# A change to a kernel

A Trainium2 kernel in Tile. Each change is traced through the code before it is run; then its result is given, and at the end why.

## The inputs

From the reference program:

~~~python
D_MODEL = 1024
BATCH = 1
SEQ = 512
DEPTH = 2
N_MIXERS = 2
EPS = 1e-6
HYENA_ORDER = 2
HYENA_EMB_DIM = 33
HYENA_BANDS = (HYENA_EMB_DIM - 1) // 2
HYENA_FILTER_HIDDEN = 64
HYENA_SHORT_CONV = 3
HYENA_FAST_DECAY_PCT = 0.3
HYENA_SLOW_DECAY_PCT = 1.5
HYENA_DECAY_TARGET = 1e-2
HYENA_N_DIRS = 2
MLA_HEADS = 8
QK_NOPE = 128
QK_ROPE = 64
V_HEAD = 128
Q_LORA = 256
KV_LORA = 128
ROPE_THETA = 10000.0
Q_BLOCK = 128
SOFTMAX_SCALE = 1.0 / math.sqrt(QK_NOPE + QK_ROPE)
N_EXPERTS = 16
EXPERT_FF = 1024
EC_CAPACITY_FACTOR = 2
kernel_name = 'hybrid_hyena_mla_ecmoe_encoder'
~~~

The reference program's inputs, by name, type and shape:

~~~text
x: float32 [1, 512, 1024]
c: float32 [1, 1024]
positions: int32 [1, 512]
ada_w: float32 [2, 1024, 6144]
ada_b: float32 [2, 6144]
norm_mix_g: float32 [2, 1024]
norm_ffn_g: float32 [2, 1024]
hy_w_in: float32 [1, 1024, 3072]
hy_b_in: float32 [1, 3072]
hy_conv_w: float32 [1, 3, 3072]
hy_conv_b: float32 [1, 3072]
hy_f_w1: float32 [1, 33, 64]
hy_f_b1: float32 [1, 64]
hy_f_w2: float32 [1, 64, 64]
hy_f_b2: float32 [1, 64]
hy_f_w3: float32 [1, 64, 2048]
hy_f_freq: float32 [1, 64]
hy_f_bias: float32 [1, 1, 1024]
hy_w_out: float32 [1, 1024, 1024]
hy_b_out: float32 [1, 1024]
mla_w_in: float32 [1, 1024, 448]
mla_q_norm_g: float32 [1, 256]
mla_w_qb: float32 [1, 256, 1536]
mla_kv_norm_g: float32 [1, 128]
mla_w_kvb: float32 [1, 128, 2048]
mla_w_out: float32 [1, 1024, 1024]
moe_w_router: float32 [2, 1024, 16]
moe_w_gate: float32 [2, 16, 1024, 1024]
moe_w_up: float32 [2, 16, 1024, 1024]
moe_w_down: float32 [2, 16, 1024, 1024]
final_norm_g: float32 [1024]
~~~

## The kernel

This version passes the check below. Parts that the changes do not touch are left out, as marked.

~~~python
import math
from contextlib import ExitStack
import concourse.bass as bass
import concourse.tile as tile
from concourse import mybir
from concourse.masks import make_identity
FT = mybir.dt.float32
FR = mybir.dt.float32r
BF16 = mybir.dt.bfloat16
I32 = mybir.dt.int32
U32 = mybir.dt.uint32
AF = mybir.ActivationFunctionType
OP = mybir.AluOpType
AX = mybir.AxisListType
P = 128
D = 1024
T = 512
NC = T // P
KD = D // P
HL = 512
EPS = 1e-6
NE = 16
CAP = 64
FF = 1024
HEADS = 8
SM_SCALE = 1.0 / math.sqrt(192.0)
TWO_PI = 2.0 * math.pi
MAGIC = 12582912.0
PI_A = 6.28125
PI_B = TWO_PI - PI_A
def build(tc, ins, out, dbg=None):
    nc = tc.nc
    ctx = ExitStack()
    with ctx:
        _build(ctx, tc, nc, ins, out, dbg)
def _build(ctx, tc, nc, I, out, dbg):
    V, S, G, TE = nc.vector, nc.scalar, nc.gpsimd, nc.tensor
    per = ctx.enter_context(tc.tile_pool(name="per", bufs=1))
    big = ctx.enter_context(tc.tile_pool(name="big", bufs=17))
    med = ctx.enter_context(tc.tile_pool(name="med", bufs=4))
    t2p = ctx.enter_context(tc.tile_pool(name="t2p", bufs=13))
    sm = ctx.enter_context(tc.tile_pool(name="sm", bufs=1))
    psp = ctx.enter_context(tc.tile_pool(name="psp", bufs=8, space=bass.MemoryType.PSUM))
    def slot(shape, name, dt=FT):
        return big.tile(shape, dt, name=name, tag="S")
    def t2(name, shape=None, dt=FT):
        return t2p.tile(shape or [P, HL], dt, name=name, tag="t2")
    def t4(shape, name):
        return med.tile(shape, FT, name=name, tag="t4")
    def bank(name="bk"):
        return psp.tile([P, HL], FT, name=name, tag="bk")
    def tap(name, ap):
        if dbg and name in dbg:
            nc.sync.dma_start(dbg[name], ap)
    def dram(name):
        return I[name]
    TT = V.tensor_tensor
    load = nc.sync.dma_start
    def split(hi, lo, src):
        S.copy(hi, src)
        TT(lo, src, hi.bitcast(FT), op=OP.subtract)
    def mm3(ps, terms):
        n = len(terms)
        for i, (ah, al, bh, bl) in enumerate(terms):
            TE.matmul(ps, ah, bh, start=(i == 0), stop=False)
            TE.matmul(ps, ah, bl, start=False, stop=False)
            TE.matmul(ps, al, bh, start=False, stop=(i == n - 1))
    def dview(name):
        return dram(name)[0].rearrange("(p o) -> p o", o=1)
    zf = t2("zf")
    load(zf[0:33, :], dram("k_zf"))
    wf = sm.tile([64, 3, 64], FT, name="wf")
    load(wf[0:33, 0, :], dram("hy_f_w1")[0])
    fb = sm.tile([P, 3], FT, name="fb")
# ... lines 75 to 94 left out
    def ada_load(l, g, k):
        w_v = dram("ada_w")[l].rearrange("(k p) n -> p k n", p=P)
        w = slot([P, 2048], "ada_w")
        load(w, w_v[:, k, g * 2048:(g + 1) * 2048])
        ada_q.append((l, g, k, w))
    dl = slot([P, D], "dl")
    load(dl, dram("k_delta").rearrange("(o n) -> o n", o=1).to_broadcast([P, D]))
    tq = sm.tile([P, 4], FT, name="tq")
    load(tq, dram("k_tq"))
    ada_load(0, 0, 0)
    fbias = per.tile([P, D], FT, name="fbias", tag="gbc")
    load(fbias[0:1], dram("hy_f_bias")[0])
    x_sb = per.tile([P, NC, D], FT, name="x_sb")
# ... lines 108 to 111 left out
    pos_i = sm.tile([4, P], I32, name="pos_i")
# ... lines 113 to 122 left out
    wrs = per.tile([P, 2, KD, NE], FT, name="wrs")
    ivf = sm.tile([P, 32], FT, name="ivf")
    Cm, Sm, IC, IS = (dft[:, i] for i in range(4))
    def late_loads():
        load(dft[:, 2:4], dram("k_dft")[2:4].rearrange("s r q m -> q s r m"))
        for l in range(2):
            load(wrs[:, l], dram("moe_w_router")[l].rearrange("(k p) e -> p k e", p=P))
        load(ivf, dram("k_invf").rearrange("(o n) -> o n", o=1).to_broadcast([P, 32]))
    ident = per.tile([P, P], FT, name="ident")
    make_identity(nc, ident)
    half = per.tile([P, NC], FT, name="half")
    V.memset(half, -0.5)
    iota1 = per.tile([P, CAP], FT, name="iota1")
    G.iota(iota1, pattern=[[1, CAP]], base=1, channel_multiplier=0, allow_small_or_imprecise_dtypes=True)
    ones = per.tile([P, P], FT, name="ones")
    V.memset(ones, 1.0)
    ones_b = per.tile([P, P], BF16, name="ones_b")
    V.memset(ones_b, 1.0)
    tri0 = t2("tri0", [P, P])
    G.iota(tri0, pattern=[[1, P]], base=0, channel_multiplier=-1, allow_small_or_imprecise_dtypes=True)
    tri_b = per.tile([P, P], BF16, name="tri_b")
    V.tensor_scalar(tri_b, tri0, 0.0, None, op0=OP.is_ge)
    sel16 = per.tile([P, NE], FT, name="sel16")
# ... lines 146 to 148 left out
    cols1 = per.tile([P, 120], FT, name="cols1")
    cols2 = per.tile([P, 43], FT, name="cols2")
    ab = per.tile([P, 96], FT, name="ab")
    pos_c = per.tile([P, NC], FT, name="pos_c")
# ... lines 153 to 157 left out
    gq = cols2[:, 40:42]
    gkv = cols2[:, 42:43]
    csr = per.tile([P, KD, 32], FT, name="csr")
    mods = {}
    def ada_step():
        l, g, k, w = ada_q.pop(0)
        if k == 0:
            ada_acc[l, g] = bank("ada")
        acc = ada_acc[l, g]
        for j in range(4):
            TE.matmul(acc[32 * j:32 * j + 32, :], csr[:, k, :], w[:, j * HL:(j + 1) * HL],
                      start=(k == 0), stop=(k == KD - 1))
        if k == KD - 1:
            row = t2("adarow")
            S.copy(row, acc)
            return lambda: ada_cols(l, g, row)
        return None
    def ada_cols(l, g, row):
        pt = bank("adat")
        for i in range(4):
            TE.transpose(pt[:, i * P:(i + 1) * P], row[:, i * P:(i + 1) * P], ident)
        col = per.tile([P, 4, 4], FT, name=f"mod{l}{g}")
        o = l * 48 + g * 16
        V.tensor_add(col, pt.rearrange("p (i j x) -> p j i x", i=4, x=32)[:, :, :, 0],
                     ab[:, o:o + 16].rearrange("p (j i) -> p j i", i=4))
        mods[l, g] = col.rearrange("p j i -> p (j i)")
    def bcast_cols(col8):
        dst = per.tile([P, D], FT, name="gbc", tag="gbc")
        for h in range(2):
            pb = bank("bc")
            for i in range(4):
                k = h * 4 + i
                dg = sm.tile([P, P], FT, name="dgp", tag="dgp", bufs=2)
                V.tensor_scalar(dg, ident, col8[:, k:k + 1], None, op0=OP.mult)
                TE.matmul(pb[:, i * P:(i + 1) * P], ones, dg, start=True, stop=True)
            S.copy(dst[:, h * HL:(h + 1) * HL], pb)
        return dst
    def scale_cols(col8, g, name):
        a = per.tile([P, KD], FT, name=name)
        V.scalar_tensor_tensor(a, col8, 1.0, g, op0=OP.add, op1=OP.mult)
        return a
    def rstd_of(src, n, width, name, late=False):
        ss = sm.tile([P, n], FT, name=name + "_ss")
        for c in range(n):
            scr = t2("scr").bitcast(BF16)
            S.activation(scr[:, 0:width], src(c), AF.Square, accum_out=ss[:, c:c + 1])
        def fin():
            r = sm.tile([P, n], FT, name=name + "_r")
            V.tensor_scalar(r, ss, 1.0 / width, EPS, op0=OP.mult, op1=OP.add)
            G.tensor_tensor(r, r, half[:, 0:n], op=OP.pow)
            return r
        return fin if late else fin()
    def diags(r, n):
        dg = t2("dg", [P, 4, P])
        for c in range(n):
            V.tensor_scalar(dg[:, c, :], ident, r[:, c:c + 1], None, op0=OP.mult)
        return dg
    def normed(r):
        xh = [slot([P, 2, D], "xh") for _ in range(2)]
        for c in range(NC):
            S.activation(xh[c // 2][:, c % 2, :], x_sb[:, c, :], AF.Copy, scale=r[:, c:c + 1])
        return xh
    def normed_T(xh):
        xT = [slot([P, 4, T], "xhT") for _ in range(2)]
        for k in range(KD):
            pt = bank("hmt")
            for c in range(NC):
                TE.transpose(pt[:, c * P:(c + 1) * P], xh[c // 2][:, c % 2, k * P:(k + 1) * P], ident)
            (V.tensor_copy if k % 2 else S.copy)(xT[k // 4][:, k % 4, :], pt)
        return xT
    def modulated(xT, A, B):
        hi = [slot([P, 4, T], "hmh", FR) for _ in range(2)]
        lo = [slot([P, 4, T], "hml", FR) for _ in range(2)]
        for k in range(KD):
            x_, h_, l_ = (t[k // 4][:, k % 4, :] for t in (xT, hi, lo))
            S.activation(h_, x_, AF.Identity, scale=A[:, k:k + 1], bias=B[:, k:k + 1])
            full = t2("hmf")
            (G if k in (3, 6) else V).tensor_scalar(full, x_, A[:, k:k + 1], B[:, k:k + 1], op0=OP.mult, op1=OP.add)
            if k:
                TT(*prev, op=OP.subtract)
            prev = (l_, full, h_.bitcast(FT))
        TT(*prev, op=OP.subtract)
        return lambda k: (hi[k // 4][:, k % 4, :], lo[k // 4][:, k % 4, :])
    def reduce_angle(dst, a, shift):
# ... lines 242 to 253 left out
    def f_layer(lhsT, rhs, i, n, dst):
        pb = bank("f")
        TE.matmul(pb[0:n, :], lhsT, rhs, start=True, stop=True)
        ang = t2("fang")
        V.tensor_scalar(ang[0:n], pb[0:n, :], fb[0:n, i:i + 1], fb[0:n, 2:3], op0=OP.add, op1=OP.mult)
        red = t2("fred")
        reduce_angle(red[0:n], ang[0:n], 0.0)
        S.activation(dst[0:n], red[0:n], AF.Sin)
    region = ExitStack()
    ET = mybir.EngineType
    region.enter_context(tc.manual_schedule(engines={ET.DVE, ET.Activation, ET.PE, ET.Pool}))
    h1 = t2("fh")
    f_layer(wf[0:33, 0, :], zf[0:33, :], 0, 64, h1)
    w3h = slot([P, 2048], "w3h", FR)
    w3l = slot([P, 2048], "w3l", FR)
    for h in range(2):
        s_ = slice(h * D, (h + 1) * D)
        S.copy(w3h[:, s_], w3r[:, s_])
        G.tensor_tensor(w3l[:, s_], w3r[:, s_], w3h[:, s_].bitcast(FT), op=OP.subtract)
    h2 = t2("fh")
    f_layer(wf[:, 1:3, :].rearrange("p a f -> p (a f)"), h1[0:64, :], 1, P, h2)
    b = bank()
    TE.transpose(b[:, 128:171], v2[0:43, :], ident[0:43, 0:43])
    V.tensor_copy(cols2, b[:, 128:171])
    hs = t2("fhs", None, FR)
    S.copy(hs, h2)
    TT(hs[64:128], h2[64:128], hs[64:128].bitcast(FT), op=OP.subtract)
    hfb = [[slot([P, 4, HL], f"hfb{d}{h}") for h in range(2)] for d in range(2)]
    decs = {}
    def decay(r):
        decs[r] = t4([P, D], "dec")
        S.activation(decs[r], dl, AF.Exp, scale=tq[:, r:r + 1])
    for r in (0, 2, 1, 3):
        decay(r)
    for r in (0, 2, 1, 3):
        for h in range(2):
            sl = slice(h * HL, (h + 1) * HL)
            pair = []
            for d in range(2):
                pb = bank("f3")
                ws_ = slice(d * D + h * HL, d * D + (h + 1) * HL)
                TE.matmul(pb, hs[:, r * P:(r + 1) * P], w3h[:, ws_], start=True, stop=False)
                TE.matmul(pb, hs[:, r * P:(r + 1) * P], w3l[:, ws_], start=False, stop=True)
                dst = t2("fd") if r % 2 == 0 else hfb[d][h][:, r, :]
                V.tensor_mul(dst, pb, decs[r][:, sl])
# ... lines 299 to 302 left out
            if r % 2 == 0:
                G.tensor_tensor(hfb[0][h][:, r, :], pair[0], pair[1], op=OP.add)
                G.tensor_tensor(hfb[1][h][:, r, :], pair[0], pair[1], op=OP.subtract)
        if r == 2:
            x_rstd = rstd_of(lambda c: x_sb[:, c, :], NC, D, "xn", late=True)
            S.activation(csr, cols2[:, 0:8, None].to_broadcast([P, KD, 32]), AF.Silu)
    r0 = x_rstd()
# ... lines 310 to 318 left out
    w1b = per.tile([P, 24], FT, name="w1b")
    edge = per.tile([P, 24, 2], FT, name="edge")
# ... lines 321 to 326 left out
    NQ = 4
    QW = D // NQ
    def butterflies(b01, b23, dst, eng):
        cp = t2("ecp")
        S.copy(cp, b23)
        sm_, df = t2("bsum", [P, 2, 2, P]), t2("bdif", [P, 2, 2, P])
        TT(sm_.rearrange("p a s n -> p (a s n)"), b01, cp, op=OP.add)
        TT(df.rearrange("p a s n -> p (a s n)"), b01, cp, op=OP.subtract)
        TT(dst[:, 0], sm_[:, 0], sm_[:, 1], op=OP.add)
        TT(dst[:, 1], sm_[:, 0], sm_[:, 1], op=OP.subtract)
        bb, d = df[:, 0], df[:, 1]
        eng(dst[:, 2, 0], bb[:, 0], d[:, 1], op=OP.subtract)
        eng(dst[:, 2, 1], bb[:, 1], d[:, 0], op=OP.add)
        eng(dst[:, 3, 0], bb[:, 0], d[:, 1], op=OP.add)
        eng(dst[:, 3, 1], bb[:, 1], d[:, 0], op=OP.subtract)
    Ks = []
    def filter_chunk(ch, late=False):
        h, o = divmod(ch * P, HL)
        sl = slice(o, o + P)
        if ch % 2 == 0:
            Ks.append(slot([P, 2, 4, 2, P], "K"))
        pbs = [bank("ek") for _ in range(2)]
        for r in range(4):
            rb = (4 - r) % 4
            pc_, ps_ = (pbs[r // 2][:, (r % 2) * 256 + j * P:(r % 2) * 256 + (j + 1) * P] for j in range(2))
            if r % 2 == 0:
                TE.matmul(pc_, Cm[:, r, :], hfb[0][h][:, r, sl], start=True, stop=True)
                TE.matmul(ps_, Sm[:, r, :], hfb[1][h][:, r, sl], start=True, stop=True)
            else:
                TE.matmul(pc_, Cm[:, r, :], hfb[0][h][:, r, sl], start=True, stop=False)
                TE.matmul(pc_, Cm[:, rb, :], hfb[1][h][:, rb, sl], start=False, stop=True)
                TE.matmul(ps_, Sm[:, r, :], hfb[0][h][:, r, sl], start=True, stop=False)
                TE.matmul(ps_, Sn[:, rb, :], hfb[1][h][:, rb, sl], start=False, stop=True)
        tail = lambda K=Ks[-1]: butterflies(pbs[0], pbs[1], K[:, ch % 2], G.tensor_tensor)
        if late:
# ... lines 362 to 369 left out
    PRE = 4
    win_v = dram("hy_w_in")[0].rearrange("(k p) n -> p k n", p=P)
    todo = [(0, g, k) for k in range(KD) for g in (1, 2)] + [(1, 0, k) for k in range(KD)]
    def ada_more(n):
        for _ in range(n):
            if todo:
                ada_load(*todo.pop(0))
    def fill(n):
        for _ in range(n):
            if fins:
                fins.pop(0)()
            if ada_q:
                f = ada_step()
                if f:
                    fins.append(f)
    raws = {}
    order = [(2, 0), (1, 0), (0, 0), (2, 1), (1, 1), (0, 1), (2, 2), (1, 2), (2, 3), (1, 3), (0, 2), (0, 3)]
    def fetch_raw(n):
        while len(raws) < min(n, len(order)):
            o, q = order[len(raws)]
            w = slot([P, KD, QW], "win")
            load(w, win_v[:, :, o * D + q * QW:o * D + (q + 1) * QW])
            raws[o, q] = w
    def split_unit(o, q, i):
        ws = slot([P, 2, KD, P], "wsp", FR)
        src = raws[o, q][:, :, i * P:(i + 1) * P]
        S.copy(ws[:, 0], src)
        G.tensor_tensor(ws[:, 1], src, ws[:, 0].bitcast(FT), op=OP.subtract)
        return ws
    def conv_chunk(ws, cc, dst):
        pb = bank("u")
        mm3(pb, [(ws[:, 0, k], ws[:, 1, k], *hm(k)) for k in range(KD)])
        S.activation(dst, pb, AF.Identity, bias=w1b[:, cc:cc + 1], scale=cw[1][:, cc:cc + 1])
        V.scalar_tensor_tensor(dst[:, 1:T], pb[:, 0:T - 1], cw[0][:, cc:cc + 1], dst[:, 1:T], op0=OP.mult, op1=OP.add)
        V.scalar_tensor_tensor(dst[:, 0:T - 1], pb[:, 1:T], cw[2][:, cc:cc + 1], dst[:, 0:T - 1], op0=OP.mult, op1=OP.add)
        V.tensor_add(dst[:, 0:T:T - 1], dst[:, 0:T:T - 1], edge[:, cc, :])
    def z_T(z):
        pz = bank("pz")
        zv = z.rearrange("p (q r) -> p r q", r=4)
        for r in range(4):
            TE.transpose(pz[:, r * P:(r + 1) * P], zv[:, r, :], ident)
        zt = t2("zt", [P, 4, P])
        S.copy(zt.rearrange("p r n -> p (r n)"), pz)
        return zt
    def z_dft(ch, zt):
        eng = TT if ch >= 7 else G.tensor_tensor
        pbs = [bank("ez") for _ in range(2)]
        for r in range(4):
            for j, M in ((0, Cm), (1, Sm)):
                o = (r % 2) * 256 + j * P
                TE.matmul(pbs[r // 2][:, o:o + P], M[:, r, :], zt[:, r, :], start=True, stop=True)
        Pz = t4([P, 4, 2, P], "Pz")
        butterflies(pbs[0], pbs[1], Pz, TT)
        K = Ks[ch // 2][:, ch % 2]
# ... lines 424 to 427 left out
        TT(md, Pz[:, :, 1], K[:, :, 0], op=OP.mult)
        TT(ma, ma, mb, op=OP.subtract)
        TT(mc, mc, md, op=OP.add)
        for s_, y in ((mb, ma), (md, mc)):
            eng(s_[:, 0::2], y[:, 0::2], y[:, 1::2], op=OP.add)
            eng(s_[:, 1::2], y[:, 0::2], y[:, 1::2], op=OP.subtract)
        Gz = Pz
        for j, s_ in ((0, mb), (1, md)):
            eng(Gz[:, 0, j], s_[:, 0], s_[:, 2], op=OP.add)
            eng(Gz[:, 2, j], s_[:, 0], s_[:, 2], op=OP.subtract)
        eng(Gz[:, 1, 0], mb[:, 1], md[:, 3], op=OP.add)
        eng(Gz[:, 1, 1], md[:, 1], mb[:, 3], op=OP.subtract)
        eng(Gz[:, 3, 0], mb[:, 1], md[:, 3], op=OP.subtract)
        eng(Gz[:, 3, 1], md[:, 1], mb[:, 3], op=OP.add)
        return Gz
    yTs = []
    def inverse(ch, Gz, x0):
        if ch % 2 == 0:
            yTs.append(slot([P, 2, 2, T], "yT", FR))
        py = bank("py")
        for r in range(4):
            for g, M in ((0, IC), (1, IS)):
                TE.matmul(py[:, r * P:(r + 1) * P], Gz[:, r, g], M[:, r, :], start=(g == 0), stop=(g == 1))
        xv = x0.rearrange("p (q r) -> p r q", r=4)
        TT(xv, py.rearrange("p (r q) -> p r q", r=4), xv, op=OP.mult)
        split(yTs[ch // 2][:, ch % 2, 0], yTs[ch // 2][:, ch % 2, 1], x0)
    def add_gated(c, h, pb, g1bc):
        sl = slice(h * HL, (h + 1) * HL)
        tm = t2("tm")
        V.tensor_mul(tm, pb, g1bc[:, sl])
        V.tensor_add(x_sb[:, c, sl], x_sb[:, c, sl], tm)
    class OutProj:
        def __init__(self, w_dram, lhs, lo_eng):
            self.w_v = w_dram.rearrange("(k p) n -> p k n", p=P)
            self.raw, self.ws, self.lhs, self.lo = [], [], lhs, lo_eng
            self.pb = {}
        def fetch(self):
            a = len(self.raw)
            w = slot([P, 2, D], "wo")
            load(w, self.w_v[:, 2 * a:2 * a + 2, :])
            self.raw.append(w)
        def split(self):
            w = self.raw[len(self.ws)]
            h, lo = slot([P, 2, D], "woh", FR), slot([P, 2, D], "wol", FR)
            for i in range(2):
                S.copy(h[:, i], w[:, i])
                (TT if i else self.lo)(lo[:, i], w[:, i], h[:, i].bitcast(FT), op=OP.subtract)
            self.ws.append((h, lo))
        def part(self, c, h, a):
            if (c, h) not in self.pb:
                self.pb[c, h] = bank("po")
            pb = self.pb[c, h]
            wh, wl = self.ws[a]
            cs_, hs_ = slice(c * P, (c + 1) * P), slice(h * HL, (h + 1) * HL)
            for i in range(2):
                k = 2 * a + i
                ah, al = (t[:, cs_] for t in self.lhs(k))
                TE.matmul(pb, ah, wh[:, i, hs_], start=(k == 0), stop=False)
                TE.matmul(pb, ah, wl[:, i, hs_], start=False, stop=False)
                TE.matmul(pb, al, wh[:, i, hs_], start=False, stop=(k == KD - 1))
    CH = [(c, h) for c in range(NC) for h in range(2)]
    class WeightStream:
        def __init__(self, l):
            self.items = [(l, n, e, a) for e in range(NE) for n in ("moe_w_gate", "moe_w_up", "moe_w_down") for a in range(4)]
            self.tiles = []
        def fetch(self, n):
            while len(self.tiles) < min(n, len(self.items)):
                l, name, e, a = self.items[len(self.tiles)]
                src = dram(name)[l, e].rearrange("(k p) n -> p k n", p=P)
                if (e, name) == (NE - 1, "moe_w_down"):
                    w = slot([P, 4, HL], "w")
                    k0 = 4 * (a % 2)
                    load(w, src[:, k0:k0 + 4, (a // 2) * HL:(a // 2 + 1) * HL])
                else:
                    w = slot([P, 2, FF], "w")
                    load(w, src[:, 2 * a:2 * a + 2, :])
                self.tiles.append(w)
        def get(self, e, m):
            self.fetch((e * 3 + m + 1) * 4)
            ts = self.tiles[(e * 3 + m) * 4:(e * 3 + m) * 4 + 4]
            if (e, m) == (NE - 1, 2):
                return lambda k, h: ts[2 * h + k // 4][:, k % 4, :]
            return lambda k, h: ts[k // 2][:, k % 2, h * HL:(h + 1) * HL]
    def moe_prep(l, A2, B2):
        wra = t2("wra", [P, KD, 32])
        V.memset(wra, 0.0)
        TT(wra[:, :, 0:NE], wrs[:, l], A2[:, :, None].to_broadcast([P, KD, NE]), op=OP.mult)
        B2r = t4([P, KD, P], "B2r")
        V.tensor_copy(B2r, B2[:, :, None].to_broadcast([P, KD, P]))
        pbz = bank("rb")
        for k in range(KD):
            TE.matmul(pbz[:, 0:NE], B2r[:, k, :], wrs[:, l, k, :], start=(k == 0), stop=(k == KD - 1))
        rb = sm.tile([P, NE], FT, name="rbias")
        V.tensor_copy(rb, pbz[:, 0:NE])
        return wra, rb
    class Router:
        def __init__(self, l, A2, B2):
            self.l, self.A2, self.B2 = l, A2, B2
            self.wra, self.rb = moe_prep(l, A2, B2)
            self.ss = sm.tile([P, NC, 2], FT, name="xss")
            self.r = sm.tile([P, NC], FT, name="xn_r")
            self.lg = sm.tile([P, NC, NE], FT, name="lgt")
            self.cand, self.sorts = None, []
        def half(self, c, h):
            scr = t2("scr").bitcast(BF16)
            S.activation(scr[:, 0:HL], x_sb[:, c, h * HL:(h + 1) * HL], AF.Square, scale=1.0 / 32.0,
                         accum_out=self.ss[:, c, h:h + 1])
        def chunk(self, c):
            ss, r, lg = self.ss, self.r[:, c:c + 1], self.lg[:, c, :]
            if self.cand is None:
                self.cand = t2("cand")
                self.top = self.cand[0:NE, HL - CAP:HL]
            xT = t4([P, KD, P], "x1T")
            for kh in range(2):
                pt = bank("x1t")
                for i in range(4):
                    k = kh * 4 + i
                    TE.transpose(pt[:, i * P:(i + 1) * P], x_sb[:, c, k * P:(k + 1) * P], ident)
                (V.tensor_copy if kh else S.copy)(xT[:, 4 * kh:4 * kh + 4, :], pt.rearrange("p (i q) -> p i q", i=4))
            V.scalar_tensor_tensor(r, ss[:, c, 0:1], EPS, ss[:, c, 1:2], op0=OP.add, op1=OP.add)
            G.tensor_tensor(r, r, half[:, 0:1], op=OP.pow)
            pl = bank("lg")
            for rr in range(2):
                for j in range(4):
                    TE.matmul(pl[32 * j:32 * j + 32, 0:P], self.wra[:, rr * 4 + j, :], xT[:, rr * 4 + j, :],
                              start=(rr == 0), stop=(rr == 1))
            part = t2("lpart", [P, P])
            V.tensor_copy(part, pl[:, 0:P])
            TE.matmul(pl[:, P:P + NE], part, sel16, start=True, stop=True)
            V.scalar_tensor_tensor(lg, pl[:, P:P + NE], r, self.rb, op0=OP.mult, op1=OP.add)
            mx = sm.tile([P, 3], FT, name="lmx", tag="lmx", bufs=2)
            V.tensor_reduce(out=mx[:, 0:1], in_=lg, op=OP.max, axis=AX.X)
# ... lines 560 to 562 left out
            V.tensor_scalar(lg, lg, mx[:, 2:3], None, op0=OP.mult)
            TE.transpose(pl[0:NE, 2 * P:3 * P], lg, ident)
            o = (0, P, 2 * P + CAP, 0)[c]
            n = CAP if c else 0
            cand = self.cand[0:NE, o:o + n + P]
            V.tensor_copy(cand[:, n:], pl[0:NE, 2 * P:3 * P])
            o = (P, 2 * P + CAP, 0, HL - CAP)[c]
            self.sorts.append((self.cand[0:NE, o:o + CAP], cand))
        def sort(self):
            dst, cand = self.sorts.pop(0)
            for i in range(0, CAP, 8):
                V.max(out=dst[:, i:i + 8], in_=cand)
                if i + 8 < CAP:
                    V.match_replace(out=cand, in_to_replace=dst[:, i:i + 8], in_values=cand, imm_value=-1.0)
    def moe(rt, g2, ws, early, on_half, on_chunk):
        A2, B2, r, lg = rt.A2, rt.B2, rt.r, rt.lg
        pf = bank("pf")
        TE.transpose(pf[:, HL - NE:HL], rt.top[:, CAP - 1:CAP].to_broadcast([NE, P]), ident[0:NE, 0:NE])
        thr = pf[:, None, HL - NE:HL].to_broadcast([P, NC, NE])
        m2 = sm.tile([P, 2, NC, NE], BF16, name="m2")
        TT(m2[:, 0], lg, thr, op=OP.is_gt)
        TT(m2[:, 1], lg, thr, op=OP.is_equal)
        pv = pf[:, 0:2 * NC * NE].rearrange("p (s c e) -> p s c e", s=2, c=NC)
        TE.matmul(pv, tri_b, m2, start=True, stop=False)
        for c in range(1, NC):
            TE.matmul(pv[:, :, c:], ones_b, m2[:, :, 0:NC - c], start=False, stop=False)
        for c in range(NC):
            TE.matmul(pv[:, 1], ones_b, m2[:, 0, c:c + 1].to_broadcast([P, NC, NE]), start=False, stop=(c == NC - 1))
        sv2 = sm.tile([P, 2, NC, NE], FT, name="sv2")
# ... lines 592 to 596 left out
        def hots(dst, pr, f):
            for e in range(2):
                for c in range(NC):
                    V.tensor_scalar(dst[:, c, e, :], iota1, sv[:, c, 2 * pr + e:2 * pr + e + 1], f(c, 2 * pr + e),
                                    op0=OP.is_equal, op1=OP.mult)
            return dst
        def gather_hots(pr):
            return hots(t2("ohT", [P, NC, 2, CAP]), pr, lambda c, e: r[:, c:c + 1])
        def gather(q, ohT):
            pg = bank("pg")
            for c in range(NC):
                for kh in range(2):
                    TE.matmul(pg[64 * kh:64 * kh + 64, :], ohT[:, c, q, :], x_sb[:, c, kh * HL:(kh + 1) * HL],
                              start=(c == 0), stop=(c == NC - 1))
            xg = t2("xg")
            S.copy(xg[:, 0:256], pg[:, 0:256])
            V.tensor_copy(xg[:, 256:512], pg[:, 256:512])
            pt = bank("pgt")
            for i in range(4):
                TE.transpose(pt[:, i * P:(i + 1) * P], xg[:, i * P:(i + 1) * P], ident)
            xs = t2("xs", [P, KD, CAP])
            for i in range(4):
                for kh in range(2):
                    k, o = 4 * kh + i, i * P + 64 * kh
                    if kh:
                        V.tensor_scalar(xs[:, k, :], pt[:, o:o + 64], A2[:, k:k + 1], B2[:, k:k + 1], op0=OP.mult, op1=OP.add)
                    else:
                        S.activation(xs[:, k, :], pt[:, o:o + 64], AF.Identity, bias=B2[:, k:k + 1], scale=A2[:, k:k + 1])
            return xs
        def scatter_hots(pr):
            og = t4([P, NC, 4, CAP], "og")
            last = pr + 1 == NE // 2
            hots(og[:, :, 0:4:2] if last else og[:, :, 0:2], pr, lambda c, e: lg[:, c, e:e + 1])
# ... lines 630 to 635 left out
            for o0 in starts:
                po = bank("oh")
                for c in range(NC):
                    TE.transpose(po[:, c * P:(c + 1) * P], og[:, c, o0:o0 + 2].rearrange("p e s -> p (e s)"), ident)
                o = t2("oh")
                S.copy(o, po)
                oh.append(o)
            return oh
# ... lines 644 to 657 left out
        def hid_T(sg):
            ph = bank("ph")
            for i in range(4):
                TE.transpose(ph[:, i * P:(i + 1) * P], sg[:, i * P:(i + 1) * P], ident)
            hT = t2("hT", [P, 4, 2, CAP])
            S.copy(hT.rearrange("p i f c -> p (i f c)"), ph)
            return hT
        def down(e, q, hT, pye):
            wd = ws.get(e, 2)
            alone = e >= NE - 2
            kd = [(k, dh) for k in range(KD) for dh in range(2)]
            if alone:
                kd.sort(key=lambda t: (t[1], t[0]) if e == NE - 1 else (t[0] // 2, t[1], t[0]))
            for k, dh in kd:
                f, i = divmod(k, 4)
                po = 64 * (k % 2 if alone else q ^ dh)
                TE.matmul(pye[dh][po:po + 64, :], hT[:, i, f, :], wd(k, dh),
                          start=(k < 1 + alone), stop=(k > KD - 2 - alone))
        def scatter(pye, oh, last=None):
# ... lines 677 to 685 left out
            def scaled(dh):
                yes[dh] = t2("ye")
                V.tensor_mul(yes[dh], pye[dh], gb[0][:, dh * HL:(dh + 1) * HL])
            scaled(0)
            if not last:
                scaled(1)
            for c, dh in cd:
                if len(yes) < 2 and c == 2:
                    scaled(1)
                pb = bank("sc")
                TE.matmul(pb, oh[dh][:, c * P:(c + 1) * P], yes[dh], start=True, stop=True)
                sl = slice(dh * HL, (dh + 1) * HL)
                V.tensor_add(dst[c // 2][:, c % 2, sl], src[c // 2][:, c % 2, sl], pb)
                if last:
# ... lines 700 to 702 left out
        for pr in range(NE // 2):
# ... lines 704 to 725 left out
            ss = sm.tile([P, NC, 2], FT, name="xs2", tag="xs2", bufs=2)
            def lastc(c, dh):
                scr = t2("scr").bitcast(BF16)
                S.activation(scr[:, 0:HL], x_sb[:, c, dh * HL:(dh + 1) * HL], AF.Square, scale=1.0 / 32.0,
                             accum_out=ss[:, c, dh:dh + 1])
                if not dh:
                    on_half(c)
                else:
                    r = sm.tile([P, 1], FT, name="xr", tag="xr", bufs=4)
                    V.scalar_tensor_tensor(r, ss[:, c, 0:1], EPS, ss[:, c, 1:2], op0=OP.add, op1=OP.add)
                    G.tensor_tensor(r, r, half[:, 0:1], op=OP.pow)
                    on_chunk(c, r)
# ... lines 738 to 747 left out
    while ada_q:
        f = ada_step()
    t_ = filter_chunk(2, late=True)
    f()
    A1 = scale_cols(mods[0, 0][:, 8:16], gmix[0], "A1")
    t3_ = filter_chunk(3, late=True)
    hm = modulated(xT, A1, mods[0, 0][:, 0:8])
    t_()
# ... lines 756 to 761 left out
    def do_T(ch):
        zts[ch] = z_T(cvs.pop(ch))
    def do_dft(ch):
        Gzs[ch] = z_dft(ch, zts.pop(ch))
    def do_inv(ch):
        inverse(ch, Gzs.pop(ch), x0s.pop(ch))
    for ch in range(PRE, KD):
        tasks.append((ch - PRE, filter_chunk, ch))
    raw_pos = {k: i for i, k in enumerate(order)}
    for u, (o, q, i) in enumerate(units):
# ... lines 772 to 795 left out
        if u == 22:
            op0.split()
    op0.split()
    op0.fetch()
    op0.fetch()
# ... lines 801 to 805 left out
    g1bc = bcast_cols(mods[0, 1][:, 0:8])
    bo = t4([P, D], "bo")
    load(bo, dram("hy_b_out").to_broadcast([P, D]))
    A2 = scale_cols(mods[0, 2][:, 0:8], gffn[0], "A2")
# ... lines 810 to 813 left out
    for _, f, ch in tasks[:-1]:
        f(ch)
    op0.split()
    for c, h in CH[:4]:
        op0.part(c, h, 1)
    tasks[-1][1](tasks[-1][2])
    op0.split()
    V.tensor_mul(bo, bo, g1bc)
    for c in range(NC):
# ... lines 823 to 838 left out
    rt.chunk(NC - 1)
    for _ in range(2):
        rt.sort()
    tap("x1", x_sb)
    m10 = mods[1, 0]
    A1b = scale_cols(m10[:, 8:16], gmix[1], "A1b")
    win_s, wqs, xhs = [], [], []
    rots = []
    todo += [(1, g, k) for g in (1, 2) for k in range(KD)]
    def mla_early():
        stream0.fetch(16 * 12)
        raw = []
        for a in range(2):
            w = slot([P, 4, 448], "mwin")
            load(w, dram("mla_w_in")[0].rearrange("(k p) n -> p k n", p=P)[:, 4 * a:4 * a + 4, :])
            raw.append(w)
        ang = t2("ang", [P, NC, 32])
        for c in range(NC):
            V.tensor_scalar(ang[:, c, :], ivf, pos_c[:, c:c + 1], None, op0=OP.mult)
        angf = ang.rearrange("p c f -> p (c f)")
        rot = t2("rot", [P, 2, NC, 32])
        rots.extend((rot[:, 0], rot[:, 1]))
        for dst, sh in ((rot[:, 0], 0.0), (rot[:, 1], math.pi / 2)):
            df = dst.rearrange("p c f -> p (c f)")
            reduce_angle(df, angf, sh)
            S.activation(df, df, AF.Sin)
        raws.update(enumerate(raw))
    def mla_half(c):
        if c < NC - 1:
            return
        for a in range(2):
            w, h, lo = raws[a], slot([P, 4, 448], "mwh", FR), slot([P, 4, 448], "mwl", FR)
            for i in range(0, 4, 2):
                S.copy(h[:, i:i + 2], w[:, i:i + 2])
                (TT if i else G.tensor_tensor)(lo[:, i:i + 2], w[:, i:i + 2], h[:, i:i + 2].bitcast(FT), op=OP.subtract)
            win_s.append((h, lo))
    def mla_chunk(c, r):
        if c % 2 == 0:
            xhs.append(slot([P, 2, D], "xh"))
        xh = xhs[-1][:, c % 2, :]
        S.activation(xh[:, 0:HL], x_sb[:, c, 0:HL], AF.Copy, scale=r)
        V.tensor_scalar(xh[:, HL:], x_sb[:, c, HL:], r, None, op0=OP.mult)
    moe(rt, mods[0, 2][:, 8:16], stream0, mla_early, mla_half, mla_chunk)
    tap("x2", x_sb)
    sn, co = rots
    ada_more(4)
    wkv = slot([P, 2048], "mwkv")
    load(wkv, dram("mla_w_kvb")[0])
    for a in range(2):
        w = slot([P, 1536], "mwq")
        load(w, dram("mla_w_qb")[0][a * P:(a + 1) * P, :])
        wqs.append(w)
    xT = [slot([P, 4, T], "xhT") for _ in range(2)]
    for c in range(NC):
        for kh in range(2):
            pt = bank("hmt")
            for i in range(4):
                k = 4 * kh + i
                TE.transpose(pt[:, i * P:(i + 1) * P], xhs[c // 2][:, c % 2, k * P:(k + 1) * P], ident)
            (V.tensor_copy if kh else S.copy)(xT[kh][:, :, c * P:(c + 1) * P], pt.rearrange("p (i q) -> p i q", i=4))
    fill(2)
    hm = modulated(xT, A1b, m10[:, 0:8])
    fill(1)
    a_sb = slot([P, NC, 448], "a_sb")
    lat = slot([P, 3, T], "lat")
    vt = [slot([P, 2, D], "vt") for _ in range(2)]
    qps = [slot([P, 4, T], "qps", FR) for _ in range(2)]
    wv_v = wkv.rearrange("p (h s x) -> p h s x", h=8, s=2)[:, :, 1, :]
    kr = t2("kr", [P, NC, 2, 2, 32])
    qds, dgs = {}, {}
    def rope(dst, src, n, c):
        cb_ = co[:, c, None, None, :].to_broadcast([P, n, 2, 32])
        sb_ = sn[:, c, None, None, :].to_broadcast([P, n, 2, 32])
        tc_, ts_ = t2("rc", [P, HL // 64, 2, 32]), t2("rs", [P, HL // 64, 2, 32])
        TT(tc_[:, 0:n], src, cb_, op=OP.mult)
        TT(ts_[:, 0:n], src, sb_, op=OP.mult)
        TT(dst[:, :, 0], tc_[:, 0:n, 0], ts_[:, 0:n, 1], op=OP.subtract)
        TT(dst[:, :, 1], tc_[:, 0:n, 1], ts_[:, 0:n, 0], op=OP.add)
    def a_chunk(c):
        pb = bank("a")
        mm3(pb[:, 0:448], [(*(t[:, c * P:(c + 1) * P] for t in hm(k)), *(t[:, k % 4, :] for t in win_s[k // 4])) for k in range(KD)])
        S.copy(a_sb[:, c, :], pb[:, 0:448])
        st = sm.tile([P, 2], FT, name="lst", tag="lst", bufs=2)
        scr = t2("scr").bitcast(BF16)
        S.activation(scr[:, 0:256], a_sb[:, c, 0:256], AF.Square, scale=1.0 / 16.0, accum_out=st[:, 0:1])
        S.activation(scr[:, 0:128], a_sb[:, c, 256:384], AF.Square, scale=1.0 / 16.0, accum_out=st[:, 1:2])
        V.tensor_scalar(st[:, 0:1], st[:, 0:1], EPS, None, op0=OP.add)
        V.tensor_scalar(st[:, 1:2], st[:, 1:2], 2.0, EPS, op0=OP.mult, op1=OP.add)
        G.tensor_tensor(st, st, half[:, 0:2], op=OP.pow)
        dg = t2("dg", [P, 2, P])
        for i in range(2):
            V.tensor_scalar(dg[:, i, :], ident, st[:, i:i + 1], None, op0=OP.mult)
        dgs[c] = dg
        rope(kr[:, c, 0:1], a_sb[:, c, 384:448].rearrange("p (n s f) -> p n s f", n=1, s=2), 1, c)
        V.tensor_copy(kr[:, c, 1], kr[:, c, 0])
    def lat_chunk(c):
        pt = bank("lat")
        for i in range(3):
            TE.matmul(pt[:, i * P:(i + 1) * P], a_sb[:, c, i * P:(i + 1) * P], dgs[c][:, i // 2, :], start=True, stop=True)
        for i in range(3):
            V.tensor_scalar(lat[:, i, c * P:(c + 1) * P], pt[:, i * P:(i + 1) * P], (gq[:, 0:1], gq[:, 1:2], gkv)[i], None, op0=OP.mult)
    def v_chunk(c):
        for h in range(2):
            pb = bank("v")
            TE.matmul(pb.rearrange("p (h x) -> p h x", x=P), lat[:, 2, c * P:(c + 1) * P], wv_v[:, 4 * h:4 * h + 4, :], start=True, stop=True)
            S.copy(vt[c // 2][:, c % 2, h * HL:(h + 1) * HL], pb)
    def qpe_chunk(c):
        pb = bank("qpe")
        for k in range(2):
            pe_v = wqs[k].rearrange("p (h x) -> p h x", x=192)[:, :, 128:192]
            TE.matmul(pb.rearrange("p (h x) -> p h x", x=64), lat[:, k, c * P:(c + 1) * P], pe_v, start=(k == 0), stop=(k == 1))
        qr = t2("qr", [P, 8, 2, 32])
        rope(qr, pb.rearrange("p (n s f) -> p n s f", s=2, f=32), 8, c)
        qd = t4([P, 8, 2, 64], "qd")
        S.copy(qd, qr.rearrange("p n s f -> p n (s f)")[:, :, None, :].to_broadcast([P, 8, 2, 64]))
        qds[c] = qd
    def qpe_T(c):
        for g in range(2):
            pt = bank("qpt")
            for i in range(4):
                TE.transpose(pt[:, i * P:(i + 1) * P], qds[c][:, 4 * g + i].rearrange("p a f -> p (a f)"), ident)
            dst = qps[g][:, :, c * P:(c + 1) * P]
            pv = pt.rearrange("p (i q) -> p i q", i=4)
            S.copy(dst, pv)
            TT(dst[64:128], pv[64:128], dst[64:128].bitcast(FT), op=OP.subtract)
    a_chunk(0)
    ada_more(2)
    fill(1)
    a_chunk(1)
    junk = sm.tile([P, 1], FT, name="junk")
    S.activation(junk, half[:, 0:1], AF.Exp)
    lat_chunk(0)
    a_chunk(2)
    lat_chunk(1)
    v_chunk(0)
    a_chunk(3)
    lat_chunk(2)
    qpe_chunk(0)
    v_chunk(1)
    qpe_chunk(1)
    lat_chunk(3)
    fill(1)
    v_chunk(2)
    qpe_chunk(2)
    v_chunk(3)
    fill(1)
    qpe_chunk(3)
    def head_qk(hd):
        res = []
        pb = bank("qn")
        for k in range(2):
            TE.matmul(pb, wqs[k][:, hd * 192:hd * 192 + 128], lat[:, k, :], start=(k == 0), stop=(k == 1))
        res.append(pb)
        pb = bank("kn")
        TE.matmul(pb, wkv[:, hd * 256:hd * 256 + 128], lat[:, 2, :], start=True, stop=True)
        res.append(pb)
        out_ = []
        for pb in res:
            h, lo = t2("qkh", None, FR), t2("qkl", None, FR)
            split(h, lo, pb)
            out_ += [h, lo]
        return out_
    hqk = {0: head_qk(0)}
    qpe_T(0)
    qpe_T(1)
    pk = bank("kpe")
    for c in range(NC):
        TE.transpose(pk[:, c * P:(c + 1) * P], kr[:, c].rearrange("p n s f -> p (n s f)"), ident)
    kph, kpl = t2("kph", None, FR), t2("kpl", None, FR)
    split(kph, kpl, pk)
    qpe_T(2)
    qpe_T(3)
    fill(1)
    oT = []
    op1 = OutProj(dram("mla_w_out")[0], lambda k: (oT[k // 2][:, k % 2, 0], oT[k // 2][:, k % 2, 1]), G.tensor_tensor)
    stream1 = WeightStream(1)
    pTs = {}
    LOOK = 2
    def scores(i):
        hd, qc = divmod(i, NC)
        qs = slice(qc * P, (qc + 1) * P)
        qh, ql, kh, kl = hqk[hd]
        pb = bank("s")
        qp = qps[hd // 4][:, hd % 4, qs]
        TE.matmul(pb, qh[:, qs], kh, start=True, stop=False)
        TE.matmul(pb, qh[:, qs], kl, start=False, stop=False)
        TE.matmul(pb, ql[:, qs], kh, start=False, stop=False)
        TE.matmul(pb, qp, kph, start=False, stop=False)
        TE.matmul(pb, qp, kpl, start=False, stop=True)
        st = sm.tile([P, 3], FT, name="st", bufs=4)
        V.tensor_reduce(out=st[:, 0:1], in_=pb, op=OP.max, axis=AX.X)
        V.tensor_scalar(st[:, 0:1], st[:, 0:1], -SM_SCALE, None, op0=OP.mult)
        pe = t2("pe")
        S.activation(pe, pb, AF.Exp, scale=SM_SCALE, bias=st[:, 0:1], accum_out=st[:, 1:2])
        V.reciprocal(st[:, 2:3], st[:, 1:2])
        V.tensor_scalar(pe, pe, st[:, 2:3], None, op0=OP.mult)
        return pe
    def probs_T(i, pe):
        hd, qc = divmod(i, NC)
        if qc == 0:
            pTs[hd] = slot([P, NC, T], "pT")
        pt = bank("pt")
        for kc in range(NC):
            TE.transpose(pt[:, kc * P:(kc + 1) * P], pe[:, kc * P:(kc + 1) * P], ident)
        V.tensor_copy(pTs[hd][:, :, qc * P:(qc + 1) * P], pt.rearrange("p (i q) -> p i q", i=4))
    def values(hd):
        po = bank("o")
        for kc in range(NC):
            TE.matmul(po, vt[kc // 2][:, kc % 2, hd * P:(hd + 1) * P], pTs[hd][:, kc, :], start=(kc == 0), stop=(kc == NC - 1))
        if hd % 2 == 0:
            oT.append(slot([P, 2, 2, T], "oT", FR))
        split(oT[-1][:, hd % 2, 0], oT[-1][:, hd % 2, 1], po)
    pes = {}
    n = HEADS * NC
    for i in range(n + LOOK + 1):
        if i < n:
            if i % NC == 2 and i // NC + 1 < HEADS:
                hqk[i // NC + 1] = head_qk(i // NC + 1)
            ada_more(1)
            fill(1)
            pes[i] = scores(i)
        if i in (18, 27, 29):
            op1.fetch()
        if i in (19, 28, 30):
            op1.split()
        if i == 22:
            m11, m12 = mods[1, 1], mods[1, 2]
            A2b = scale_cols(m12[:, 0:8], gffn[1], "A2b")
            B2b = m11[:, 8:16]
            g1bc = bcast_cols(m11[:, 0:8])
            rt = Router(1, A2b, B2b)
        if i >= n:
            op1.part(*CH[i - n], 0)
        j = i - LOOK
        if 0 <= j < n:
            probs_T(j, pes.pop(j))
        j -= 1
        if j >= 0 and j % NC == NC - 1:
            if j == n - 1:
                for c, h in CH[LOOK + 1:4]:
                    op1.part(c, h, 0)
                for c, h in CH[:4]:
                    op1.part(c, h, 1)
            values(j // NC)
    op1.fetch()
    op1.split()
    for c, h in CH[:4]:
        op1.part(c, h, 2)
    for c, h in CH:
        for a in range(3 if (c, h) in CH[:4] else 0, 4):
            op1.part(c, h, a)
            if c > 1 and (h, a) == (0, 0):
                rt.chunk(c - 1)
                rt.sort()
        add_gated(c, h, op1.pb[c, h], g1bc)
        rt.half(c, h)
        if (c, h) == (1, 0):
            rt.chunk(0)
        if c == 1 and h:
            stream1.fetch(12)
    rt.chunk(NC - 1)
    for _ in range(2):
        rt.sort()
    tap("x3", x_sb)
    fgs = []
    o_v = out[0].rearrange("(c p) d -> p c d", p=P)
    def out_early():
        fg = t4([P, D], "fg")
        load(fg[0:1], dram("final_norm_g").rearrange("(o n) -> o n", o=1))
        for h in range(2):
            sl = slice(h * HL, (h + 1) * HL)
            pb = bank("fg")
            TE.matmul(pb, ones[0:1, :], fg[0:1, sl], start=True, stop=True)
            S.copy(fg[:, sl], pb)
        fgs.append(fg)
    def out_half(c):
        if c < 2:
            G.tensor_tensor(x_sb[:, c, 0:HL], x_sb[:, c, 0:HL], fgs[0][:, 0:HL], op=OP.mult)
    def out_chunk(c, r):
        for h in range(2):
            sl = slice(h * HL, (h + 1) * HL)
            if h == 0 and c < 2:
                S.activation(x_sb[:, c, sl], x_sb[:, c, sl], AF.Copy, scale=r)
            else:
                V.scalar_tensor_tensor(x_sb[:, c, sl], x_sb[:, c, sl], r, fgs[0][:, sl], op0=OP.mult, op1=OP.mult)
            load(o_v[:, c, sl], x_sb[:, c, sl])
    moe(rt, m12[:, 8:16], stream1, out_early, out_half, out_chunk)
def shape_constants():
    import numpy as np
    f32 = np.float32
    L = T
    th = math.pi * (2 * np.arange(P) + 1) / 1024.0
    n = 4 * np.arange(P)[None, :] + np.arange(4)[:, None]
    angle = n[:, :, None] * th[None, None, :]
    fwd_c, fwd_s = np.cos(angle), np.sin(angle)
    inv_c = np.swapaxes(fwd_c, 1, 2) / 512.0
    inv_s = np.swapaxes(fwd_s, 1, 2) / 512.0
    k_dft = np.stack([fwd_c, fwd_s, inv_c, inv_s]).astype(f32)
    t = np.linspace(0.0, 1.0, L, dtype=f32)
    w = f32(2.0 * math.pi) * np.arange(L, dtype=f32) / f32(L)
    f = np.linspace(1e-4, 15.0, 16, dtype=f32)
    a = f[None, :] * w[:, None]
    z = np.concatenate([t[:, None], np.cos(a), -np.sin(a)], axis=-1).astype(f32)
    order = n.reshape(-1)
    k_zf = np.ascontiguousarray(z[order].T)
    lo = math.log(1e-2) / 0.3
    hi = math.log(1e-2) / 1.5
    k_delta = np.abs(np.linspace(lo, hi, D, dtype=f32))
    k_tq = np.ascontiguousarray(-t[n].T)
    k_invf = (f32(10000.0) ** (-np.arange(0, 64, 2, dtype=f32) / f32(64))).astype(f32)
    return {"k_dft": k_dft, "k_zf": k_zf, "k_delta": k_delta, "k_tq": k_tq, "k_invf": k_invf}
_INS = ['x', 'c', 'positions', 'ada_w', 'ada_b', 'norm_mix_g', 'norm_ffn_g', 'hy_w_in', 'hy_b_in', 'hy_conv_w',
# ... lines 1151 to 1153 left out
def kernel(**inputs):
# ... lines 1155 to 1161 left out
    for name, a in data.items():
        arrays[f"in_{name}"] = a
        handles[name] = nc.dram_tensor(f"in_{name}", a.shape, mybir.dt.from_np(a.dtype), kind="ExternalInput").ap()
    o = nc.dram_tensor("out_0", (1, T, D), FT, kind="ExternalOutput").ap()
# ... lines 1166 to 1170 left out
~~~

## The check

Each version is built for the chip and then run in the instruction-level simulator with its race detector on. The run must end, and the outputs must be finite and agree with the reference within bounds. A version can fail by a data race, a semaphore race, a deadlock, NaN or inf, wrong values, a read of memory that it has not written, or a refusal by the build. The simulator fills memory that was never written with NaN and refuses most reads of bytes that still belong to an earlier tile. Tile gives a tile its slot at its first write; tiles of one tag take their slots in the order in which the code first writes them, while other ready work may be reordered; a deadlock over slots is found when the kernel is built. The race detector takes semaphore waits and drains, with what follows from them, as order. Queue order serves between TensorE's matmuls and transposes, except in the row-tile case below; on another engine it does not order a compute instruction's write after an earlier compute instruction's read, whatever the distance. It also counts as data races, when nothing orders them, two engines on one PSUM bank and 32-partition quadrant, reads included; two matmuls from different row tiles of one tiling mode into one bank and quadrant; and two Pool instructions in which different Q7 cores both read or both write the same 16 partitions, the cores being counted from each operand's start partition. A wait on an engine's compute instruction covers its earlier compute instructions. Most reads of SBUF or PSUM bytes last written under another tensor's name are refused, padding included.

## Change 1, to the kernel above

~~~diff
--- before.py
+++ after.py
@@ -901,7 +901,7 @@
     fill(1)
     a_sb = slot([P, NC, 448], "a_sb")
     lat = slot([P, 3, T], "lat")
-    vt = [slot([P, 2, D], "vt") for _ in range(2)]
+    lt = slot([P, 2, NC, P], "lt", FR)
     qps = [slot([P, 4, T], "qps", FR) for _ in range(2)]
     wv_v = wkv.rearrange("p (h s x) -> p h s x", h=8, s=2)[:, :, 1, :]
     kr = t2("kr", [P, NC, 2, 2, 32])
@@ -929,6 +929,9 @@
         for i in range(2):
             V.tensor_scalar(dg[:, i, :], ident, st[:, i:i + 1], None, op0=OP.mult)
         dgs[c] = dg
+        ckv = a_sb[:, c, 256:384]
+        S.activation(lt[:, 0, c], ckv, AF.Copy, scale=st[:, 1:2])
+        V.scalar_tensor_tensor(lt[:, 1, c], ckv, st[:, 1:2], lt[:, 0, c].bitcast(FT), op0=OP.mult, op1=OP.subtract)
         rope(kr[:, c, 0:1], a_sb[:, c, 384:448].rearrange("p (n s f) -> p n s f", n=1, s=2), 1, c)
         V.tensor_copy(kr[:, c, 1], kr[:, c, 0])
     def lat_chunk(c):
@@ -937,11 +940,6 @@
             TE.matmul(pt[:, i * P:(i + 1) * P], a_sb[:, c, i * P:(i + 1) * P], dgs[c][:, i // 2, :], start=True, stop=True)
         for i in range(3):
             V.tensor_scalar(lat[:, i, c * P:(c + 1) * P], pt[:, i * P:(i + 1) * P], (gq[:, 0:1], gq[:, 1:2], gkv)[i], None, op0=OP.mult)
-    def v_chunk(c):
-        for h in range(2):
-            pb = bank("v")
-            TE.matmul(pb.rearrange("p (h x) -> p h x", x=P), lat[:, 2, c * P:(c + 1) * P], wv_v[:, 4 * h:4 * h + 4, :], start=True, stop=True)
-            S.copy(vt[c // 2][:, c % 2, h * HL:(h + 1) * HL], pb)
     def qpe_chunk(c):
         pb = bank("qpe")
         for k in range(2):
@@ -970,17 +968,13 @@
     lat_chunk(0)
     a_chunk(2)
     lat_chunk(1)
-    v_chunk(0)
     a_chunk(3)
     lat_chunk(2)
     qpe_chunk(0)
-    v_chunk(1)
     qpe_chunk(1)
     lat_chunk(3)
     fill(1)
-    v_chunk(2)
     qpe_chunk(2)
-    v_chunk(3)
     fill(1)
     qpe_chunk(3)
     def head_qk(hd):
@@ -1036,15 +1030,19 @@
     def probs_T(i, pe):
         hd, qc = divmod(i, NC)
         if qc == 0:
-            pTs[hd] = slot([P, NC, T], "pT")
+            pTs[hd] = [slot([P, NC, T], "pT", FR) for _ in range(2)]
         pt = bank("pt")
         for kc in range(NC):
             TE.transpose(pt[:, kc * P:(kc + 1) * P], pe[:, kc * P:(kc + 1) * P], ident)
-        V.tensor_copy(pTs[hd][:, :, qc * P:(qc + 1) * P], pt.rearrange("p (i q) -> p i q", i=4))
+        split(*(t[:, :, qc * P:(qc + 1) * P] for t in pTs[hd]), pt.rearrange("p (i q) -> p i q", i=4))
     def values(hd):
+        pl = bank("ol")
+        ph, pw = pTs[hd]
+        mm3(pl, [(lt[:, 0, kc], lt[:, 1, kc], ph[:, kc], pw[:, kc]) for kc in range(NC)])
+        ol = t4([P, HL], "ol")
+        S.activation(ol, pl, AF.Copy, scale=gkv)
         po = bank("o")
-        for kc in range(NC):
-            TE.matmul(po, vt[kc // 2][:, kc % 2, hd * P:(hd + 1) * P], pTs[hd][:, kc, :], start=(kc == 0), stop=(kc == NC - 1))
+        TE.matmul(po, wv_v[:, hd], ol, start=True, stop=True)
         if hd % 2 == 0:
             oT.append(slot([P, 2, 2, T], "oT", FR))
         split(oT[-1][:, hd % 2, 0], oT[-1][:, hd % 2, 1], po)
@@ -1069,10 +1067,7 @@
             rt = Router(1, A2b, B2b)
         if i >= n:
             op1.part(*CH[i - n], 0)
-        j = i - LOOK
-        if 0 <= j < n:
-            probs_T(j, pes.pop(j))
-        j -= 1
+        j = i - LOOK - 1
         if j >= 0 and j % NC == NC - 1:
             if j == n - 1:
                 for c, h in CH[LOOK + 1:4]:
@@ -1080,6 +1075,9 @@
                 for c, h in CH[:4]:
                     op1.part(c, h, 1)
             values(j // NC)
+        j += 1
+        if 0 <= j < n:
+            probs_T(j, pes.pop(j))
     op1.fetch()
     op1.split()
     for c, h in CH[:4]:
~~~

### Trace

1. Hunks in diff order.
   - `vt` (two "S" tiles) becomes `lt`, one "S" tile `[P, 2, NC, P]` of FR, 4096 bytes per partition.
   - `a_chunk` writes `lt[:, 0, c]` on ScalarE and `lt[:, 1, c]` on VectorE, from `a_sb` and `st[:, 1:2]`.
   - `v_chunk` and its four calls go, with their "v" banks.
   - `pTs[hd]` becomes two FR "S" tiles, filled through `split`.
   - `values` gains bank "ol", the t4 tile `ol` and a matmul with `wv_v[:, hd]`.
   - In the loop, `values` now runs before `probs_T`.

2. Does the algebra hold? Before, v[key, x] was the sum over latent of lat[latent, key]·wv[latent, x], with lat = ckv·r·gkv. Now `lt` holds ckv·r with keys on partitions and latent on the free axis. `TE.matmul` computes lhsT.T @ rhs, so `lt[:, 0, kc]` [key, latent] against `ph[:, kc]` [key, q] gives [latent, q] in `pl`. `S.activation(ol, pl, AF.Copy, scale=gkv)` applies gkv per partition, and the partition is latent. `wv_v[:, hd]` is [latent, 128], so `po` is [x, q], the former layout. The reordering of sums is exact apart from rounding.

3. Does `st` hold the inverse RMS when `lt` is written? `G.tensor_tensor(st, st, half[:, 0:2], op=OP.pow)` precedes it. Column 1 is (2·ss/256 + EPS) to the power -0.5, ss/128 in effect, which is the value that the `dg` diagonal takes for i = 2 (`i // 2` = 1). VectorE computes ckv·r − hi with `hi` read through `bitcast(FT)`, so hi + lo restores ckv·r. Tile orders Pool, then ScalarE, then VectorE by the tile accesses. The tag "lst" has 2 buffers and `st` is not needed after its own `a_chunk`; it closes.

4. Are the operands legal? The `lt` operands are in SBUF and start at partition 0; FR outputs have 4 bytes. `ol` reads PSUM on ScalarE, which the Trainium skill's PSUM page allows. In `mm3` all four operands are FR; in the last matmul `wv_v` and `ol` are both FT. Each output is 512 fp32 columns, one bank. The `split` call passes hi and lo as `[P, 4, 128]` views and `pt` rearranged to the same shape. GpSimd touches no PSUM here.

5. Accumulation flags: `mm3` for four terms starts at i = 0 and stops at i = 3 on the third product, 12 matmuls in all. `po` is one matmul with start and stop. Each group has a bank of its own, so no other group's start clears its bits.

6. Could two engines meet on bank `pt`? `S.copy(hi, src)` reads it, then `TT(lo, src, hi.bitcast(FT), ...)` needs that copy's output, so VectorE waits for ScalarE. The transposes complete before either. In `values`, `pl` is read by ScalarE alone, and `po` by the same `split` as before. No pair is left unordered.

7. Loop trips by hand.
   - i = 5: j = 2, no `values`; then `probs_T(3)` completes head 0.
   - i = 6: j = 3, `values(0)`; then `probs_T(4)` first writes the tiles of head 1.
   - i = 22: j = 19, `values(4)`; then `probs_T(20)`.
   - i = 33: `probs_T(31)`.
   - i = 34: j = 31 equals n − 1, the parts of row 1 are issued, then `values(7)`; j = 32 is skipped.
   
   Every score tile is popped once and each head is whole before its `values`.

8. "S" slots, 17, before the loop. After the MoE: `xh` 2, `mwh`/`mwl` 4, ada 4, `wkv` 1, `wqs` 2 = 13; `xhT` makes 15. `xh` goes (13), `fill(2)` leaves 11, `modulated` makes 15, `xhT` goes (13), `fill(1)` leaves 12. `a_chunk(0)` adds `a_sb` and `lt`: 14. `ada_more(2)` gives 16, `fill(1)` 15, `lat` 16. After `a_chunk(3)` eight tiles go. The earlier first write of `lt` fits.

9. "S" slots in the loop. `wkv` now lives until `values(7)`. Base: `wkv`, `wqs` 2, `lat`, `lt`, `qps` 2 = 7; `pT` 2 gives 9, plus one passing ada tile up to i = 9. At i = 19: two `oT`, `wo` and the new split pair give 14. At i = 26 the last `head_qk` releases `wqs` and `lat`. At i = 30: `wkv`, `lt`, `qps` 2, `pT` 2, `oT` 3, six split weights, one `wo` = 16; then `wo` goes and the fourth `oT` comes: 16. `values(6)` reads the pair of head 6 before `probs_T(28)` writes the next pair, so only two are live. The limit of 17 is never reached.

10. Can the new order close a cycle through "t2" (13)? At i = 22 the live tiles are `hqk` 8, `kph`/`kpl` 2 and three `pe`, so `wra` is a fourteenth and needs `pe` 20 to be transposed. Between them in code now stands `values(4)`. It takes banks `pl` and `po`, t4 tile `ol` and no "t2" tile. Its `pT` pair was filled by i = 21, and `oT` has a slot. The `B2r` copy and the `rb` matmuls do not read `wra`. So none of the new resources depends on `wra`, and `probs_T(20)` can release the slot. Whether strict manual order still applies there is on unprinted lines; that order would block the original too, before the altered `values` is reached, so the new block adds no edge to the wait.

11. PSUM banks, 8: at i = 34 the output projection holds four (`CH[:4]`), `pl` and `po` make six. During i = 0 to 9 one ada accumulator is held beside passing banks. At i = 33 two held and one `pt`. This closes.

12. t4, 4 buffers: the four `qd` tiles are read last in `qpe_T(3)`, before the first `ol` at i = 6. At i = 22 `B2r` passes and its readers are the `rb` matmuls. Each `ol` is freed by its single matmul. Later x1T tiles find these free.

13. Are all bytes written first? `lt[:, 0:2, c]` is filled for c = 0..3 by four `a_chunk` calls, full 128 columns. `pTs[hd]` is filled at four `qc` offsets, all kc. `gkv` and `wkv` keep their writers. A search of the printed lines finds no remaining `vt` or `v_chunk`.

14. Precision: three FR products with hi/lo on both sides drop only lo·lo, the scheme that `a_chunk` and the output projections use; the probabilities are normalised to at most 1. The final product is fp32.

15. Forecast: no fault emerges. The riskiest new access is the paired `pT` allocation with `wkv` held longer; it is closed by calling `values(j // NC)` ahead of `probs_T`, which keeps the peak at 16 of 17. The residual doubt is the unprinted scheduling mode around i = 22. The version is expected to pass.

Verdict before the run: it passes the check (chance of passing: 87 in 100).

### Result

The version passed the check.

## Why change 1 passed

A near version deadlocked:

~~~text
DeadlockException: Deadlock detected!
Tile dgp_6316 (needed by I-6317, InstTensorScalarPtr from kernel.py::191) is waiting for a slot of tag 'dgp' (without tag= or offset=, a tile's tag is its name) of pool 'sm' (bufs=2); all of that tag's slots are held by dgp_6310, dgp_6313.
Tile ol_5826 (needed by I-5827, InstActivation from kernel.py::1043) is waiting for a slot of tag 't2' of pool 't2p' (bufs=13); all of that tag's slots are held by kph_5582, kpl_5583, pe_5744, pe_5770, pe_5809, qkh_5659, qkh_5663, qkh_5786, qkh_5790, qkl_5660, qkl_5664, qkl_5787, qkl_5791.
If the tiles on a line above must be live at the same time, raise bufs= for their tag or give some of them another tag.
[cut]
~~~

From that version to this one:

~~~diff
--- before.py
+++ after.py
@@ -1040,5 +1040,5 @@
         ph, pw = pTs[hd]
         mm3(pl, [(lt[:, 0, kc], lt[:, 1, kc], ph[:, kc], pw[:, kc]) for kc in range(NC)])
-        ol = t2("ol")
+        ol = t4([P, HL], "ol")
         S.activation(ol, pl, AF.Copy, scale=gkv)
         po = bank("o")
~~~

At each steady `values` trip the "t2" tag is full. At i = 6, after `hqk[i // NC + 1] = head_qk(i // NC + 1)` and `pes[i] = scores(i)`, it holds eight `qkh`/`qkl` tiles (heads 1 and 2), `kph`, `kpl` and three `pe` (4, 5, 6): 13 of 13.

The near version's `ol = t2("ol")` asked for a fourteenth. Its message lists exactly these 13 holders, with `ol_5826` waiting.

A `pe` is freed only by the transposes of `probs_T`. These write a "bk" bank first written after `po = bank("o")`, and the `po` matmul reads `ol`. Since tiles of one tag are first written in code order, this closes the cycle: `ol` needs a `pe` slot, the `pe` needs `pt`, `pt` comes after `po`, `po` needs `ol`. The message names the slot wait and holders; the rest of the cycle is likely, from the code and the stated tag rule. The `dgp` line is likely downstream, in `bcast_cols` at i = 22.

`ol = t4([P, HL], "ol")` takes the "t4" tag of four instead. The four `qd` tiles are last read in `qpe_T(3)`, before the loop, and each `ol` is freed by its one matmul.

On a chip. No chip run of this version is shown, and a pass in the simulator leaves that open.

The trace in hindsight. Steps 10 and 12 carry the pass: step 10 counts "t2" full and says `values` "takes banks `pl` and `po`, t4 tile `ol` and no "t2" tile", but only for i = 22; the same fullness already holds at i = 6.

Step 9 is false in "`wkv`, `lt`, `qps` 2, `pT` 2, `oT` 3, six split weights, one `wo` = 16". `qps[0]` is last read by `scores(15)`, so one `qps` is live and the sum is 15; its 14 at i = 19 is 13.

Step 15 repeats this in "keeps the peak at 16 of 17" and ranks the `pT` pair as riskiest, where the near version broke on `ol` in "t2".

Step 10's doubt on manual order rested on unprinted lines; the pass shows no block at i = 22.

To carry over. When a change adds a temporary between a tile's write and the step that frees it, count the live tiles of its tag at that trip, and check whether the freeing step's own output tile must be first written after one that needs the temporary.
